# A change to a kernel

A Trainium2 kernel in raw Bass. Each change is traced through the code before it is run; then its result is given, and at the end why.

## The inputs

From the reference program:

~~~python
D_MODEL = 2048
BATCH = 1
SEQ = 256
DEPTH = 1
HEAD_DIM = 128
N_HEADS_FOX = 8
N_HEADS_DIL = 8
DIL_PATTERNS = ((128, 1), (512, 4), (2048, 16))
Q_BLOCK = 128
D_FF = 5632
CONV_WIDTH = 3
EPS = 1e-6
NEG_INF = -1e30
W_FOX = N_HEADS_FOX * HEAD_DIM
W_DIL = N_HEADS_DIL * HEAD_DIM
IN_SPLITS = (W_FOX, W_FOX, W_FOX, N_HEADS_FOX, W_DIL, W_DIL, W_DIL, D_MODEL, D_MODEL)
IN_COLS = sum(IN_SPLITS)
kernel_name = "hybrid_fox_dilated_convffn"
_drawn_inputs = setup_inputs
def setup_inputs(seed: int = 0) -> dict:
    key = jax.random.key(seed)
    ks = jax.random.split(key, 20)
    f32 = jnp.float32
    def nrm(k, shape, scale):
        return jax.random.normal(k, shape, f32) * scale
    return {
        "x": jax.random.normal(ks[0], (BATCH, SEQ, D_MODEL), f32),
        "g_attn": 1.0 + nrm(ks[1], (DEPTH, D_MODEL), 0.02),
        "w_in": nrm(ks[2], (DEPTH, D_MODEL, IN_COLS), D_MODEL ** -0.5),
        "b_forget": 3.0 + nrm(ks[3], (DEPTH, N_HEADS_FOX), 0.5),
        "g_q_fox": 1.0 + nrm(ks[4], (DEPTH, N_HEADS_FOX, HEAD_DIM), 0.02),
        "g_k_fox": 1.0 + nrm(ks[5], (DEPTH, N_HEADS_FOX, HEAD_DIM), 0.02),
        "g_q_dil": 1.0 + nrm(ks[6], (DEPTH, N_HEADS_DIL, HEAD_DIM), 0.02),
        "g_k_dil": 1.0 + nrm(ks[7], (DEPTH, N_HEADS_DIL, HEAD_DIM), 0.02),
        "w_br_fox": nrm(ks[8], (DEPTH, W_FOX, D_MODEL), W_FOX ** -0.5),
        "w_br_dil": nrm(ks[9], (DEPTH, W_DIL, D_MODEL), W_DIL ** -0.5),
        "w_out": nrm(ks[10], (DEPTH, D_MODEL, D_MODEL), D_MODEL ** -0.5),
        "g_ffn": 1.0 + nrm(ks[11], (DEPTH, D_MODEL), 0.02),
        "w_up": nrm(ks[12], (DEPTH, D_MODEL, 2 * D_FF), D_MODEL ** -0.5),
        "w_conv": nrm(ks[13], (DEPTH, CONV_WIDTH, 2 * D_FF), CONV_WIDTH ** -0.5),
        "b_conv": nrm(ks[14], (DEPTH, 2 * D_FF), 0.02),
        "w_down": nrm(ks[15], (DEPTH, D_FF, D_MODEL), D_FF ** -0.5),
    }
def setup_inputs(seed=0):
    import zlib
    import numpy as np
    out = dict(_drawn_inputs(seed))
    spreads = {}
    factors = {'g_attn': 6.108,
     'g_q_fox': 8.0,
     'g_k_fox': 8.0,
     'g_q_dil': 8.0,
     'g_k_dil': 8.0,
     'g_ffn': 3.962,
     'b_conv': 3.969}
    for name, (base, spread) in spreads.items():
        noise = np.random.default_rng([zlib.crc32(name.encode()), seed]).standard_normal(out[name].shape)
        drawn = base * np.exp(spread * noise) if base else spread * noise
        out[name] = __import__('jax').numpy.asarray(drawn.astype(out[name].dtype))
    for name, factor in factors.items():
        out[name] = (out[name] * factor).astype(out[name].dtype)
    return out
~~~

## The kernel

This version passes the check below. Parts that the changes do not touch are left out, as marked.

~~~python
import numpy as np
from contextlib import ExitStack
import concourse.bass as bass
from concourse import mybir
P = 128
SEQ = 256
RT = SEQ // P
DM = 2048
HD = 128
NHEADS = 16
D_FF = 5632
NB = 512
KU = 2
UNIT = KU * NB
UPR = 8
KT = DM // P
# ... lines 17 to 22 left out
BLOCKS = D_FF // NB
CT = NB // P
RING = 6
QU = 2
HK = KU * QU
GATE_UNIT = 24
PAIRS = 7
QK = 3
PLAIN = UPR - 2 * QU
LATE = 4
STEPS = ("P3", "P1", "P7", "P6", "P5", "P2", "P4")
QX = 2 * QU
# ... lines 35 to 42 left out
def uses_before(i, q):
    return (PAIRS + 1 if q < QU else 0) + i - first_block(q)
def added_before(i, q):
    before = 2 * PAIRS + 2 if q < QU else 0
    return before + sum(1 if fourth_by_transfer(b, q) else 2 for b in range(first_block(q), i))
def by_transfer_before(i, q):
    return sum(fourth_by_transfer(b, q) for b in range(first_block(q), i))
def fourth_by_transfer(i, q):
    return i < FULL or i >= WHOLE and q in (0, QX - 1)
# ... lines 52 to 58 left out
    units = []
# ... lines 60 to 75 left out
OUT_UNIT = BR_UNIT + 4 * UPR
def out_units():
# ... lines 78 to 83 left out
    units = third(0) + product("P3") + third(1) + product("P1") + third(2) + product("P7") + product("P6")
    units += plain(0, 0) + product("P5") + plain(0, 1) + plain(1, 0) + product("P2") + plain(0, 2)
    return units + product("P4") + plain(0, 3) + plain(1, 1, 2, 3) + third(*range(3, UPR))
OUTS = out_units()
# ... lines 88 to 90 left out
FF_UNIT = OUT_UNIT + len(OUTS)
GATE_PARTS = ("P3", "P5", "P6")
# ... lines 93 to 104 left out
        unit = GATES[n - GATE_UNIT]
    elif OUT_UNIT <= n < FF_UNIT:
        unit = OUTS[n - OUT_UNIT]
# ... lines 108 to 125 left out
    return (0, 2) if m % 2 else (1, 3)
HEAD_UNITS = [(0, 0), (1, 0), (0, 1), (1, 1)] + [(R, u) for R in range(3) for u in range(UPR) if u > 1 or R == 2]
HEAD_AT = {unit: n for n, unit in enumerate(HEAD_UNITS)}
# ... lines 129 to 134 stand in the diff
        def down(u):
            block = i - 1 if u < LATE else i - 2
            if block < 0 or (i == BLOCKS - 1 and u == LATE - 1):
                return []
            return [("D", block, u)]
        def product(name, of=i):
            return [("S", of, name, q) for q in range(quarters(of))]
# ... lines 142 to 158 left out
        if i >= WHOLE:
            units += product("P3") + down(4) + product("P1") + product("P7") + down(5) + product("P6") + down(6)
            units += down(7) + product("P5") + down(0) + down(1) + product("P2")
            units += product("P4") + down(2) if i == BLOCKS - 1 else down(2) + product("P4") + down(3)
            continue
        units += product("P3") + some("P1", 0) + down(4) + some("P1", 1, 2) + some("P7", 0, 1) + down(5)
        units += some("P7", 2)
        units += product("P6") + down(6) + product("P5") + down(7) + plain(1, 0, 1) + down(0) + down(1)
# ... lines 167 to 178 stand in the diff
SHIFTED = (14, 15)
def seeded(i):
    return 0 <= i < BLOCKS - 2
def seeds_before(i, c):
# ... lines 183 to 188 stand in the diff
    before = raw_use(FF_UNIT - 1)[1] if slot_of(k) < RAW_SLOTS else 0
    return before + sum(slot_of(m) == slot_of(k) for m in range(k + 1))
LAST_OWN = ("P5", "P6", "P3", "P1")
LAST_STEPS = ("P3", "P1", "P6", "P5", "P7")
LAST_AT = {name: len(STEPS) + n + 1 for n, name in enumerate(LAST_STEPS)}
PART_AT = {name: n + 1 for n, name in enumerate(STEPS)}
# ... lines 195 to 198 left out
S_GATT = S_ID + P
S_GFFN = S_GATT + KT
# ... lines 201 to 203 left out
S_WC = S_SEL + 8
# ... lines 205 to 215 left out
def decoder_layer(nc, x, x_t, smalls, consts, w_in, w_fox, w_dil, w_out, w_up, w_down, decay_dram, out):
# ... lines 217 to 224 left out
    out_rows = out.rearrange("b (r p) n -> p (b r) n", p=P)
# ... lines 226 to 228 left out
    with ctx:
        def sb(name, shape, dt=f32):
            return ctx.enter_context(nc.sbuf_tensor(name, shape, dt))
        def sem(name):
            return ctx.enter_context(nc.semaphore(name))
# ... lines 234 to 236 left out
        w_hi = sb("w_hi", [P, RING, KU, NB], f32r)
        w_lo = sb("w_lo", [P, RING, KU, NB], f32r)
# ... lines 239 to 245 left out
        work = sb("work", [P, 8192])
        odd = sb("odd", [P, 3072])
        tmp = sb("tmp", [P, RT, NB])
# ... lines 249 to 252 left out
        wf = sb("wf", [P, 2 * SEQ], f32r)
        st = sb("st", [P, 96])
        acc = ctx.enter_context(nc.psum_tensor("acc", [P, 8, 512], f32))
        bank = [acc[:, i, :] for i in range(8)]
# ... lines 257 to 263 left out
        xr = work[:, 4096:8192].rearrange("p (r n) -> p r n", r=RT)
# ... lines 265 to 280 left out
        silu = work[:, 1024:2048].rearrange("p (j s) -> p j s", j=CT)
# ... lines 282 to 294 left out
        def gate_part(name, kt, parts):
            if name in GATE_PARTS:
                part = parts[:, GATE_PARTS.index(name), kt, :]
                return part[:, 0:P], part[:, P:2 * P]
            if name in ("P1", "P7"):
                part = own[:, ("P1", "P7").index(name), kt, :]
# ... lines 301 to 318 left out
        own_more = own_parts[:, :].rearrange("p (b k s) -> p b k s", b=4, s=2 * P)
        def last_of(name, k):
            if name in LAST_OWN:
                part = own_more[:, LAST_OWN.index(name), k, :]
                return part[:, 0:P], part[:, P:2 * P]
            kt, r = {"P7": (12, 1), "P2": (14, 0), "P4": (14, 1)}[name]
            return actB[:, kt + k, r * P:r * P + P], actB[:, kt + k, SEQ + r * P:SEQ + r * P + P]
        def last_half(name, half):
# ... lines 327 to 332 stand in the diff
            return odd[:, m * HK * P:(m + 1) * HK * P].rearrange("p (k s) -> p k s", k=HK)
        decay_all = work[:, 4096:6144].rearrange("p (h s) -> p h s", s=SEQ)
        decay = work[0:8, 3072:3072 + SEQ]
        key_squares = work[:, 7168:8192].rearrange("p (r n) -> p r n", r=RT)
        key_rows = work[:, 3072:4096].rearrange("p (r n) -> p r n", r=RT)
        def rows_of_heads(nth):
            return key_rows if nth % 2 and nth > 1 else tmp
# ... lines 340 to 365 left out
        x_at = [raw_x[:, q, :] for q in range(QU)] + [raw_at[6], raw_at[4]]
# ... lines 367 to 381 left out
        smalls_in, consts_in, wf_in, x_again, out_done = (
# ... lines 383 to 387 left out
        x_loaded = [sem(f"x_loaded{q}") for q in range(QX)]
        y_loaded = [sem(f"y_loaded{q}") for q in range(QX)]
        x_summed = [sem(f"x_summed{q}") for q in range(QX)]
        y_summed = [sem(f"y_summed{q}") for q in range(QX)]
        hi_done, lo_done, used = sem("hi_done"), sem("lo_done"), sem("unit_used")
# ... lines 393 to 411 left out
        y_added = [sem(f"y_added{q}") for q in range(QX)]
        p1_copied, v_copied, u0_copied, u1_copied = sem("p1_copied"), sem("v_copied"), sem("u0_copied"), sem("u1_copied")
        c11_done, c12_done, c21_done, c22_done = sem("c11_done"), sem("c12_done"), sem("c21_done"), sem("c22_done")
        gate_ready, val_ready, tap2, conv_done, silu_done = (
            sem("gate_ready"), sem("val_ready"), sem("tap2"), sem("conv_done"), sem("silu_done"))
        up_scaled = sem("up_scaled")
        h_made, h_part_hi, h_part_lo = sem("h_made"), sem("h_part_hi"), sem("h_part_lo")
        g_p1, g_v, g_u0, g_u1 = sem("g_p1"), sem("g_v"), sem("g_u0"), sem("g_u1")
        g_c11, g_c12, g_c21, g_c22 = sem("g_c11"), sem("g_c12"), sem("g_c21"), sem("g_c22")
        g_v7, g_sig, kept_hi, kept_lo = (
            sem("g_v7"), sem("g_sig"), sem("kept_hi"), sem("kept_lo"))
        a_ready, a_hi, a_lo, d_added = sem("a_ready"), sem("a_hi"), sem("a_lo"), sem("d_added")
        d_seeded = sem("d_seeded")
        row_max, den_ready, rden_ready, dil_merged, tap1, ss_ready, fa_sum, fa_neg = (
            sem("row_max"), sem("den_ready"), sem("rden_ready"), sem("dil_merged"), sem("tap1"),
# ... lines 427 to 433 stand in the diff
        @block.sync
        def _(sp):
            def load(R, u, col):
# ... lines 437 to 439 left out
                elif n > RAW_SLOTS:
                    sp.wait_ge(lo_done, n - RAW_SLOTS)
# ... lines 442 to 444 left out
            def load_late(n, src):
                if n >= BR_UNIT + RAW_SLOTS:
                    sp.wait_ge(lo_done, n - RAW_SLOTS)
                s = raw_use(n)[0]
                sp.dma_start(raw[:, s, :].rearrange("p (k n) -> p k n", k=KU), src).then_inc(w_loaded[s], 16)
# ... lines 450 to 468 left out
            def load_gate_b11(c, q):
                to = raw_x[:, q, :].rearrange("p (k n) -> p k n", k=KU)
                sp.dma_start(to, pair_tile(0, c, q)).then_inc(x_loaded[q], 16)
            def load_gate_b21(c, q):
                to = raw_x[:, q, :].rearrange("p (k n) -> p k n", k=KU)
                sp.dma_start(to, pair_tile(0, c, QU + q)).then_inc(x_loaded[q], 16)
# ... lines 475 to 479 left out
            def load_b11(i, q):
                sp.dma_start(x_at[q], up_tile(0, i, first_pair(q))).then_inc(x_loaded[q], 16)
            def load_b21(i, q):
                sp.dma_start(x_at[q], up_tile(0, i, second_pair(q))).then_inc(x_loaded[q], 16)
            def load_b22(i, q):
                sp.dma_start(y_at[q], up_tile(1, i, second_pair(q))).then_inc(y_loaded[q], 16)
            def load_unit(unit):
                s = slot_of(LOAD_AT[unit])
                to = raw_at[s]
                if unit[0] == "U":
# ... lines 490 to 495 stand in the diff
                    to = to.rearrange("p (k n) -> p k n", k=KU)
                sp.dma_start(to, src).then_inc(w_loaded[s], 16)
            for u in range(UPR):
# ... lines 499 to 513 left out
            sp.dma_start(xr[:, 0, :], x_rows[:, 0, :]).then_inc(x_in[0], 16)
            for u in range(2, UPR):
                load(1, u, 1024)
                if u == 3:
                    sp.dma_start(xr[:, 1, :], x_rows[:, 1, :]).then_inc(x_in[1], 16)
# ... lines 519 to 558 left out
            def load_out(k):
                unit = OUT_LOADS[k]
                if unit[0] == "G":
                    _, c, side, j = unit
                    src = pair_tile(side, c, 2 * QU + j)
                else:
                    src = pair_tile(2, PAIRS, unit[1])
                s = raw_use(OUT_AT[unit])[0]
                sp.dma_start(raw[:, s, :].rearrange("p (k n) -> p k n", k=KU), src).then_inc(w_loaded[s], 16)
            for k in range(RAW_SLOTS):
                sp.wait_ge(lo_done, OUT_UNIT - RAW_SLOTS + k)
                load_out(k)
            for n, unit in enumerate(OUTS, OUT_UNIT):
                if unit[0] != "H":
                    k = OUT_LOAD_AT[unit] + RAW_SLOTS
                    if k < len(OUT_LOADS):
                        sp.wait_ge(lo_done, n)
# ... lines 576 to 578 left out
                if name == "P5":
                    sp.wait_ge(lo_done, n)
                    load_gate_b21(c, q)
                elif name == "P2":
                    sp.wait_ge(y_added[q], 2 * c + 2)
                    load_b11(0, q)
                elif name == "P4":
                    sp.wait_ge(lo_done, n)
                    load_b22(0, q)
            sp.wait_ge(o_lo, NHEADS)
            for k in range(2):
                load_unit(LOADS[k])
# ... lines 591 to 597 stand in the diff
                        sp.wait_ge(lo_done, n)
                        load_unit(LOADS[k])
                    continue
                _, i, name, q = unit
                if unit == ("S", 1, "P6", 0):
                    sp.wait_ge(lo_done, n)
                    for k in SHIFTED:
                        load_unit(LOADS[next_in_slot(k)])
                if name == "P5":
                    sp.wait_ge(lo_done, n)
                    load_b21(i, q)
                elif name == "P2" and i + 1 < BLOCKS:
                    if fourth_by_transfer(i, q):
                        sp.wait_ge(lo_done, n)
                    else:
                        sp.wait_ge(y_added[q], added_before(i, q) + 2)
                    load_b11(i + 1, q)
                    if i == FULL - 1 and q == QU - 1:
                        sp.wait_ge(part_lo, len(STEPS))
                        load_b11(FULL, QU)
# ... lines 618 to 623 stand in the diff
                    if i == FULL - 1 and q == QU - 1:
                        sp.wait_ge(more_lo, len(STEPS))
                        load_b22(FULL, QU)
# ... lines 627 to 641 stand in the diff
                    for k, kt in enumerate(kts):
                        a_h = act[:, kt, r * P:(r + 1) * P]
                        a_l = act[:, kt, SEQ + r * P:SEQ + (r + 1) * P]
                        o = banks[r][:, :]
                        nc.tensor.matmul(o, lhsT=a_h, rhs=w_hi[:, s, k, :], start=first and k == 0, stop=False,
                                         skip_group_check=onto_seed)
                        nc.tensor.matmul(o, lhsT=a_h, rhs=w_lo[:, s, k, :], start=False, stop=False,
# ... lines 649 to 656 stand in the diff
                s = n % RING
                for r in rows:
                    o = (o0, o1)[r]
                    if r == 1 and u0_wait:
                        pe.wait_ge(u0_copied, u0_wait)
                    for k, kt in enumerate(kts):
                        a_h = act[:, kt, r * P:(r + 1) * P]
                        a_l = act[:, kt, SEQ + r * P:SEQ + (r + 1) * P]
                        nc.tensor.matmul(o, lhsT=a_h, rhs=w_hi[:, s, k, :], start=False, stop=False,
                                         skip_group_check=True)
                        nc.tensor.matmul(o, lhsT=a_h, rhs=w_lo[:, s, k, :], start=False, stop=False,
                                         skip_group_check=True)
                        mm = nc.tensor.matmul(o, lhsT=a_l, rhs=w_hi[:, s, k, :], start=False,
                                              stop=kt == KT - 1, skip_group_check=True)
                if 1 in rows:
                    mm.then_inc(used, 1)
            def product_unit(n, name, q, o, first, last):
                pe.wait_ge(lo_done, n)
                s = n % RING
                for k in range(KU):
                    if q == QX - 1:
                        a_h, a_l = last_of(name, k)
                    else:
                        part = part_of(name)[:, KU * q + k, :] if q < QU else more_of(name)[:, k, :]
                        a_h, a_l = part[:, 0:P], part[:, P:2 * P]
                    nc.tensor.matmul(o, lhsT=a_h, rhs=w_hi[:, s, k, :], start=first and k == 0, stop=False,
                                     skip_group_check=True)
                    nc.tensor.matmul(o, lhsT=a_h, rhs=w_lo[:, s, k, :], start=False, stop=False,
                                     skip_group_check=True)
                    mm = nc.tensor.matmul(o, lhsT=a_l, rhs=w_hi[:, s, k, :], start=False, stop=last and k == KU - 1,
                                          skip_group_check=True)
# ... lines 688 to 1016 left out
            def product(n, i, name, q):
                if q == 0:
# ... lines 1019 to 1028 left out
                    elif name == "P6":
                        pe.wait_ge(p1_copied, i + 1)
                    elif name == "P5":
                        pe.wait_ge(v_copied, i + 1)
                    elif name == "P2":
                        pe.wait_ge(p1_copied, i + 1)
# ... lines 1035 to 1042 left out
                o = bank[{"P3": 1, "P1": 0, "P7": 3, "P6": 0, "P5": 0, "P2": 2, "P4": 3}[name]][:, :]
                product_unit(n, name, q, o, q == 0 and name in ("P3", "P1", "P7"), q == quarters(i) - 1)
            def plain_up(n, i, side, j, rows=(0, 1)):
                if i == 0 and side == 1 and j % 2 == 0:
                    pe.wait_ge(plain_lo, j // 2 + 1)
                kt = KU * (2 * quarters(i) + j)
                o0, o1 = (bank[1], bank[0]) if side else (bank[2], bank[3])
                act = actA if kt < 3 * CT else actB
# ... lines 1051 to 1057 stand in the diff
                if u == 0:
                    pe.wait_ge(a_lo, i + 1)
                if u % 2 == 0:
                    if i == BLOCKS - 2 and c == 2:
                        pe.wait_ge(c12_done, BLOCKS)
# ... lines 1063 to 1081 stand in the diff
                        turn_val(BLOCKS - 1)
                    elif unit[2] == LATE and unit[1] < BLOCKS - 2:
                        turn_val(unit[1] + 1)
                    continue
                if unit[0] == "U":
# ... lines 1087 to 1112 left out
        def _(act):
            def high(n):
                if n >= UNITS:
                    return
                if pair_product(n):
                    _, c, name, q = pair_product(n)
                    src = raw_x[:, q, :] if name in ("P1", "P5", "P2") else raw_y[:, q, :]
                    if name == "P1":
                        act.wait_ge(x_loaded[q], 16 * (2 * c + 1))
                    elif name == "P5":
                        act.wait_ge(x_summed[q], 16 * (c + 1))
                    elif name == "P2":
                        act.wait_ge(x_loaded[q], 16 * (2 * c + 2))
# ... lines 1126 to 1129 left out
                    elif name == "P6":
                        act.wait_ge(y_added[q], 2 * c + 1)
                    else:
                        act.wait_ge(y_added[q], 2 * c + 2)
                elif n < FF_UNIT:
# ... lines 1135 to 1144 stand in the diff
                    blocks = uses_before(i, q)
                    y_sums = blocks + by_transfer_before(i, q)
                    if name == "P1":
                        act.wait_ge(x_loaded[q], 16 * (2 * blocks + 1))
                    elif name == "P5":
                        act.wait_ge(x_summed[q], 16 * (blocks + 1))
                    elif name == "P2":
                        act.wait_ge(x_loaded[q], 16 * (2 * blocks + 2))
# ... lines 1153 to 1156 left out
                    elif name == "P6":
                        act.wait_ge(y_added[q], added_before(i, q) + 1)
                    elif not fourth_by_transfer(i, q):
                        act.wait_ge(y_added[q], added_before(i, q) + 2)
                    else:
                        act.wait_ge(y_summed[q], 16 * (y_sums + 2))
                if n >= RING:
                    act.wait_ge(used, n - RING + 1)
# ... lines 1165 to 1294 left out
            for slot in range(3 * UPR):
# ... lines 1296 to 1302 left out
                if slot in (8, 15, 23):
                    R = (8, 15, 23).index(slot)
# ... lines 1305 to 1532 left out
            def running_sum(n, unit):
# ... lines 1534 to 1554 left out
                elif unit == ("S", i, "P2", QX - 1) and i >= WHOLE:
                    act.wait_ge(used, n + 1)
                    act.wait_ge(val_ready, i)
                    nc.scalar.activation(val[0], bank[2][:, :], ACT.Copy, scale=xrs2[:, 0:1]).then_inc(c11_done, 1)
                elif unit == ("U", i, 0, plain_units(i) - 1):
# ... lines 1560 to 1562 left out
                    nc.scalar.activation(val[0], bank[2][:, :], ACT.Copy, scale=xrs2[:, 0:1]).then_inc(c11_done, 1)
                elif unit == ("U", i, 1, plain_units(i) - 1):
# ... lines 1565 to 1567 left out
                    nc.scalar.activation(gate[1], bank[0][:, :], ACT.Copy, scale=xrs2[:, 1:2]).then_inc(u1_copied, 1)
            def seed_down(i, c):
# ... lines 1570 to 1572 left out
                else:
                    act.wait_ge(d_added, 8 * i + 2 * c)
                nc.scalar.activation(acc[:, 5:7, :], xr[:, :, c * NB:(c + 1) * NB], ACT.Copy).then_inc(d_seeded, 1)
            def down_out(n, unit):
                kind, i = unit[0], unit[1]
                if kind != "D" or unit[2] % 2 == 0:
                    return
                c = unit[2] // 2
                if seeded(i):
                    act.wait_ge(used, n + 1)
                    nc.scalar.activation(xr[:, :, c * NB:(c + 1) * NB], acc[:, 5:7, :], ACT.Copy).then_inc(d_added, RT)
# ... lines 1584 to 1592 stand in the diff
                    x2t_copy(3, bank[4:6])
                    plain_high(3)
                elif unit == ("S", 1, "P7", 1):
                    newest_tap(0, 1)
                elif unit == ("S", 1, "P5", QU - 1):
                    hidden_high(0)
                if unit == ("S", 1, "P6", 1):
                    high(n - 1 + RING)
                if unit != ("S", 1, "P6", 0):
                    high(n + RING)
                if unit == ("S", 0, "P5", QU - 1):
                    x2_squares(3)
# ... lines 1605 to 1610 stand in the diff
                    elif unit == ("D", BLOCKS - 2, LATE):
                        hidden_high(BLOCKS - 1)
                    elif unit[2] == 6 and unit[1] < BLOCKS - 2:
# ... lines 1614 to 1616 left out
                    elif unit == ("D", FULL - 1, 3):
# ... lines 1618 to 1664 left out
        def _(dve):
            def low(n):
                if n >= UNITS:
                    return
                pair = pair_product(n)
                if pair:
                    _, c, name, q = pair
# ... lines 1672 to 1691 stand in the diff
                dve.wait_ge(scores, h + 1)
                parts = ((0, P), (P, 3 * P))
                if dil:
                    nc.vector.tensor_tensor(prob[:, :], bank[4][:, 0:3 * P], bias[:, :], ALU.add).then_inc(biased, 1)
                    dve.wait_ge(biased, h - 7)
                for i, (a, b) in enumerate(parts):
                    if dil:
                        t = nc.vector.reduce_max(mx[:, i:i + 1], prob[:, a:b], AX.X)
                    else:
                        t = nc.vector.tensor_tensor_reduce(out=prob[:, a:b], in0=bank[4][:, a:b], in1=bias[:, a:b],
                                                           scale=1.0, scalar=-3.0e38, op0=ALU.add, op1=ALU.max,
# ... lines 1703 to 1705 left out
                nc.vector.tensor_scalar(nmx, mx, -1.0, None, ALU.mult).then_inc(maxed, 1)
                dve.wait_ge(exped, h + 1)
                if dil:
                    for i, (a, b) in enumerate(parts):
                        t = nc.vector.tensor_tensor_reduce(out=prob[:, a:b], in0=prob[:, a:b], in1=count[:, a:b],
                                                           scale=1.0, scalar=0.0, op0=ALU.mult, op1=ALU.add,
# ... lines 1712 to 1731 left out
            def scaled_low(dst_src, kt, bank_half, gains, done):
                dst, src = dst_src
# ... lines 1734 to 1736 left out
            def part_low(name):
                dve.wait_ge(part_hi, PART_AT[name])
                hi, lo, part = part_of(name)[:, :, 0:P].bitcast(f32), part_of(name)[:, :, P:2 * P], fp32_part[name]
# ... lines 1740 to 2088 left out
            def x2_norm():
                dve.wait_ge(x2_sq, 8)
                nc.vector.tensor_reduce(out=xss, in_=ssp.rearrange("p (r c) -> p r c", r=RT), axis=AX.X,
                                        op=ALU.add).then_inc(sums_x, 1)
                dve.wait_ge(sums_x, 3)
                nc.vector.tensor_scalar(xms, xss, 1.0 / DM, EPS, ALU.mult, ALU.add).then_inc(ms_x, 1)
            def older_tap(i, side, tap):
# ... lines 2096 to 2107 left out
                t.then_inc(tap1 if tap else conv_done, 1)
            def hidden(i):
                dve.wait_ge(silu_done, i + 1)
                dve.wait_ge(conv_done, 2 * i + 2)
                nc.vector.tensor_tensor(silu, conv, silu, ALU.mult).then_inc(a_ready, 1)
            def hidden_low(i):
                dve.wait_ge(a_hi, i + 1)
                nc.vector.tensor_tensor(hidden_of(i)[:, :, SEQ:2 * SEQ], silu, hidden_of(i)[:, :, 0:SEQ].bitcast(f32),
# ... lines 2116 to 2132 stand in the diff
                nc.vector.scalar_tensor_tensor(out=part, in0=o, scalar=scale, in1=part, op0=ALU.mult, op1=ALU.add)\
                    .then_inc(done, 1)
            def empty_banks(n, unit):
                kind, i = unit[0], unit[1]
                if kind == "D" and unit[2] % 2 == 1:
                    if not seeded(i):
                        add_down(n, i, unit[2] // 2)
                    if unit[2] == 1 and FULL <= i + 1 < BLOCKS:
                        dve.wait_ge(u1_copied, i + 2)
                        result(bank[3][:, :], nrs2[:, 1:2], gate[1], c22_done)
                elif unit == ("D", i, 0) and WHOLE <= i + 1 < BLOCKS:
                    dve.wait_ge(u0_copied, i + 2)
                    result(bank[1][:, :], xrs2[:, 0:1], gate[0], c12_done)
                elif unit == ("S", i, "P4", QX - 1) and i >= WHOLE:
                    dve.wait_ge(used, n + 1)
                    dve.wait_ge(v_copied, i + 1)
                    result(bank[3][:, :], xrs2[:, 1:2], val[1], c21_done)
                elif unit == ("D", i, 0) and 0 < i + 1 < FULL:
                    dve.wait_ge(u1_copied, i + 2)
                    result(bank[3][:, :], nrs2[:, 1:2], gate[1], c22_done)
                elif unit == ("U", i, 1, plain_units(i) - 1):
                    dve.wait_ge(used, n + 1)
                    dve.wait_ge(u0_copied, i + 1)
                    dve.wait_ge(up_scaled, 1)
                    result(bank[1][:, :], xrs2[:, 0:1], gate[0], c12_done)
                    if i == 0:
                        dve.wait_ge(u1_copied, 1)
                        dve.wait_ge(nrs_ready, 1)
                        result(bank[3][:, :], nrs2[:, 1:2], gate[1], c22_done)
                elif unit == ("U", 0, 0, 2) or unit == ("U", i, 0, plain_units(i) - 1) and i:
                    dve.wait_ge(used, AT["U", i, 0, plain_units(i) - 1] + 1)
                    dve.wait_ge(v_copied, i + 1)
                    dve.wait_ge(up_scaled, 2)
# ... lines 2166 to 2178 stand in the diff
                        older_tap(BLOCKS - 1, 1, 1)
                        older_tap(BLOCKS - 1, 1, 0)
                        hidden(BLOCKS - 1)
                    elif i == BLOCKS - 2 and u == LATE:
# ... lines 2183 to 2240 left out
        def _(pool):
# ... lines 2242 to 2310 left out
            def add_tile(side, i, kt_pair, to, done):
                nc.gpsimd.dma_start(to, w_up[1 - side, i, kt_pair, :, :], accum_op=ALU.add).then_inc(done, 16)
            for n, unit in enumerate(FFN, FF_UNIT):
# ... lines 2314 to 2316 left out
                if name == "P3":
                    pool.wait_ge(lo_done, n)
                    add_tile(1, i, first_pair(q), y_at[q], y_summed[q])
                elif name == "P7":
                    pool.wait_ge(y_added[q], added_before(i, q) + 1)
                    add_tile(1, i, first_pair(q), x_at[q], x_summed[q])
                elif name == "P6" and fourth_by_transfer(i, q):
                    pool.wait_ge(lo_done, n)
                    add_tile(0, i, second_pair(q), y_at[q], y_summed[q])
# ... lines 2326 to 2331 stand in the diff
    c[:, C_U:C_U + P] = i <= s
    c[:, C_M:C_M + P] = 1.0
    for n, d in enumerate((i - s, i - s + P, i - s)):
        at = slice(n * P, (n + 1) * P)
# ... lines 2336 to 2340 left out
def kernel(x, g_attn, w_in, b_forget, g_q_fox, g_k_fox, g_q_dil, g_k_dil, w_br_fox, w_br_dil, w_out, g_ffn,
# ... lines 2342 to 2344 left out
    def tiles(v):
# ... lines 2346 to 2359 left out
    up = np.ascontiguousarray(np.asarray(w_up)[0].reshape(UPR, KU, P, 2, BLOCKS, NB).transpose(3, 4, 0, 2, 1, 5))
    up = up.reshape(2, BLOCKS, UPR, P, UNIT)
# ... lines 2362 to 2374 left out
~~~

## The check

Each version is built for the chip and then run in the instruction-level simulator with its race detector on. The run must end, and the outputs must be finite and agree with the reference within bounds. A version can fail by a data race, a semaphore race, a deadlock, NaN or inf, wrong values, a read of memory that it has not written, or a refusal by the build. The simulator fills memory that was never written with NaN and refuses most reads of bytes that still belong to an earlier tile.

## Change 1, to the kernel above

~~~diff
--- before.py
+++ after.py
@@ -129,6 +129,13 @@
 ROUND_BANKS = ((2, 3), (0, 1), (2, 3))
 PAIR_LOADS_AT = {14: (1, 0), 17: (1, 1), 20: (0, 0), 23: (0, 1)}
 OUT_BANKS = {"P3": 3, "P1": 0, "P7": 2, "P6": 0, "P5": 0, "P2": 1, "P4": 2}
+TAIL_STEPS = ("P1", "P7", "P6", "P5", "P2", "P4", "P3")
+TAIL_BANKS = {"P1": 4, "P6": 4, "P5": 4, "P7": 7, "P4": 7, "P2": 2, "P3": 5}
+TAIL_TILE = {"P1": 4, "P2": 5, "P3": 7}
+TAIL_SUMS = {"P4": (0, (7, 6, 4, 5)), "P6": (1, (7, 6, 4)), "P7": (2, (7, 6)), "P5": (3, (4, 6))}
+TAIL_PARTS = ("P1", "P7", "P6", "P5", "P3")
+TAIL_MADE = {"P5": 13, "P6": 14, "P7": 15, "P3": 16}
+TAIL_STORES = ((0, 0), (1, 0), (0, 1), (1, 1), (1, 3), (0, 2), (1, 2), (0, 3))
 def ffn_units():
     units = []
     for i in range(BLOCKS):
@@ -167,12 +174,13 @@
         units += some("P2", 0, 1) + some("P4", 0, 1) + some("P2", 2) + some("P4", 2)
         units += plain(0, 0) + down(2) + plain(0, 1) + down(3)
     units += [("D", BLOCKS - 2, u) for u in range(LATE - 1, UPR)]
-    units += [("D", BLOCKS - 1, u) for u in range(UPR)]
+    units += [("D", BLOCKS - 1, u) for u in range(LATE)]
+    units += [("T", BLOCKS - 1, name) for name in TAIL_STEPS]
     return units
 FFN = ffn_units()
 AT = {unit: FF_UNIT + m for m, unit in enumerate(FFN)}
 UNITS = FF_UNIT + len(FFN)
-LOADS = [unit for unit in FFN if unit[0] != "S"]
+LOADS = [unit for unit in FFN if unit[0] in ("U", "D", "O") or unit[0] == "T" and unit[2] in TAIL_TILE]
 LOAD_AT = {unit: m for m, unit in enumerate(LOADS)}
 FIRST_SLOTS = (8, 9, 0, 1, 2, 3)
 SLOTS = 10
@@ -183,6 +191,10 @@
     return 4 * i + c
 def slot_of(k):
     return FIRST_SLOTS[k % len(FIRST_SLOTS)]
+def tail_sum_loads(q):
+    return 2 * uses_before(BLOCKS, q) + 1
+def tail_sum_adds(q):
+    return uses_before(BLOCKS, q) + next(len(tiles) - 1 for at, tiles in TAIL_SUMS.values() if at == q)
 def next_in_slot(k):
     return next((m for m in range(k + 1, len(LOADS)) if slot_of(m) == slot_of(k)), len(LOADS))
 def load_count(k):
@@ -327,6 +339,15 @@
             if name in LAST_OWN:
                 return own_more[:, LAST_OWN.index(name), :, half * P:half * P + P]
             return actB[:, 12:14, half * SEQ + P:half * SEQ + 2 * P]
+        def tail_part(name):
+            if name == "P7":
+                return wf[:, :].rearrange("p (k s) -> p k s", k=KU)
+            return own_more[:, LAST_OWN.index(name), :, :]
+        t11, t21 = silu[:, 0:2, 0:P], silu[:, 0:2, P:SEQ]
+        t12, t22 = silu[:, 2:4, 0:P], silu[:, 2:4, P:SEQ]
+        def tail_sum(m):
+            return work[:, m * KU * P:(m + 1) * KU * P].rearrange("p (k s) -> p k s", k=KU)
+        fp32_tail = {"P1": t11, "P5": tail_sum(0), "P6": tail_sum(1), "P7": tail_sum(2), "P3": tail_sum(3)}
         def hidden_of(i):
             return actA[:, 2 * CT:3 * CT, :] if i % 2 else actA[:, 3 * CT:4 * CT, :]
         def sum_at(m):
@@ -427,7 +448,7 @@
             sem("ss_ready"), sem("fa_sum"), sem("fa_neg"))
         decay_rows = [sem(f"decay_rows{m}") for m in range(4)]
         decay_summed, decay_out, decay_kept = sem("decay_summed"), sem("decay_out"), sem("decay_kept")
-        biased, slope_now, warm, row0_done = sem("biased"), sem("slope_now"), sem("warm"), sem("row0_done")
+        biased, slope_now, warm = sem("biased"), sem("slope_now"), sem("warm")
         block = ctx.enter_context(nc.Block())
         def prepared(h):
             return 2 * (h + 1) if h < 8 else 16 + h - 7
@@ -490,6 +511,8 @@
                     src = up_tile(unit[2], unit[1], 2 * quarters(unit[1]) + unit[3])
                 elif unit[0] == "D":
                     src = w_down[unit[1], unit[2], :, :]
+                elif unit[0] == "T":
+                    src = w_down[unit[1], TAIL_TILE[unit[2]], :, :]
                 else:
                     _, c, u = unit
                     src = w_out_v[:, KU * u:KU * u + KU, NB * c:NB * c + NB]
@@ -591,7 +614,12 @@
             for k in range(RAW_SLOTS):
                 sp.wait_ge(lo_done, FF_UNIT - RAW_SLOTS + k)
                 load_unit(LOADS[2 + k])
+            def load_tail_base(q):
+                base = next(tiles[0] for at, tiles in TAIL_SUMS.values() if at == q)
+                sp.dma_start(x_at[q], w_down[BLOCKS - 1, base, :, :]).then_inc(x_loaded[q], 16)
             for n, unit in enumerate(FFN, FF_UNIT):
+                if unit[0] == "T" and unit[2] not in TAIL_TILE:
+                    continue
                 if unit[0] != "S":
                     k = next_in_slot(LOAD_AT[unit])
                     if k < len(LOADS) and LOAD_AT[unit] not in SHIFTED:
@@ -618,6 +646,12 @@
                     elif i == WHOLE - 1 and q == QX - 2:
                         sp.wait_ge(more_lo, LAST_AT["P5"])
                         load_b11(WHOLE, QX - 1)
+                elif name == "P2":
+                    if fourth_by_transfer(i, q):
+                        sp.wait_ge(lo_done, n)
+                    else:
+                        sp.wait_ge(y_added[q], added_before(i, q) + 2)
+                    load_tail_base(q)
                 elif name == "P4" and i + 1 < BLOCKS:
                     sp.wait_ge(lo_done, n)
                     load_b22(i + 1, q)
@@ -627,15 +661,14 @@
                     elif i == WHOLE - 1 and q == QX - 2:
                         sp.wait_ge(more_lo, LAST_AT["P5"])
                         load_b22(WHOLE, QX - 1)
-            for c in range(4):
-                for r in range(RT):
-                    sp.wait_ge(d_added, 8 * (BLOCKS - 1) + 2 * c + r + 1)
-                    sp.dma_start(out_rows[:, r, c * NB:(c + 1) * NB], xr[:, r, c * NB:(c + 1) * NB])\
-                        .then_inc(out_done, 16)
+            for m, (r, c) in enumerate(TAIL_STORES):
+                sp.wait_ge(d_added, 8 * (BLOCKS - 1) + m + 1)
+                sp.dma_start(out_rows[:, r, c * NB:(c + 1) * NB], xr[:, r, c * NB:(c + 1) * NB])\
+                    .then_inc(out_done, 16)
             sp.wait_ge(out_done, 16 * 4 * RT)
         @block.tensor
         def _(pe):
-            def rows_unit(n, act, kts, banks, first, last, row0=None, onto_seed=False):
+            def rows_unit(n, act, kts, banks, first, last, onto_seed=False):
                 pe.wait_ge(lo_done, n)
                 s = n % RING
                 for r in range(RT):
@@ -649,8 +682,6 @@
                                          skip_group_check=onto_seed)
                         mm = nc.tensor.matmul(o, lhsT=a_l, rhs=w_hi[:, s, k, :], start=False,
                                               stop=last and k == KU - 1, skip_group_check=onto_seed)
-                    if row0 is not None and r == 0:
-                        mm.then_inc(row0, 1)
                 mm.then_inc(used, 1)
             def plain_unit(n, act, kts, o0, o1, u0_wait, rows=(0, 1)):
                 pe.wait_ge(lo_done, n)
@@ -1051,7 +1082,7 @@
                 plain_unit(n, act, (kt, kt + 1), o0[:, :], o1[:, :], i + 1 if side and j == 0 else 0, rows)
             def down_pair(i, c):
                 at = 4 * (i - BLOCKS + 2) + c
-                pairs = {2: (0, 1), 3: (2, 3), 4: (5, 6), 5: (0, 1), 6: (2, 3), 7: (4, 7)}.get(at, (5, 6))
+                pairs = {2: (0, 1), 3: (2, 3), 4: (5, 6), 5: (0, 1)}.get(at, (5, 6))
                 return bank[pairs[0]], bank[pairs[1]]
             def down_unit(n, i, u):
                 c = u // 2
@@ -1063,19 +1094,51 @@
                         pe.wait_ge(u1_copied, BLOCKS)
                     elif i == BLOCKS - 2 and c == 3:
                         pe.wait_ge(c21_done, BLOCKS)
-                    elif i == BLOCKS - 1 and c < 3:
+                    elif i == BLOCKS - 1:
                         pe.wait_ge(d_added, 8 * i - 4 + 2 * c)
-                    elif i == BLOCKS - 1:
-                        pe.wait_ge(conv_done, 2 * BLOCKS)
                     elif seeded(i):
                         pe.wait_ge(d_seeded, seeds_before(i, c) + 1)
                     elif i or c:
                         pe.wait_ge(d_added, 8 * i + 2 * c)
-                last = i == BLOCKS - 1 and u == UPR - 1
                 k = KU * (u % 2)
                 rows_unit(n, hidden_of(i), (k, k + 1), down_pair(i, c), u % 2 == 0 and not seeded(i), u % 2 == 1,
-                          row0_done if last else None, seeded(i))
+                          seeded(i))
+            def tail_product(n, name):
+                if name == "P1":
+                    pe.wait_ge(conv_done, 2 * BLOCKS)
+                elif name == "P6" or name == "P2":
+                    pe.wait_ge(p1_copied, BLOCKS + 1)
+                elif name == "P5":
+                    pe.wait_ge(g_v, PAIRS + 2)
+                elif name == "P4":
+                    pe.wait_ge(g_v7, PAIRS + 2)
+                elif name == "P3":
+                    pe.wait_ge(d_seeded, seeds_before(BLOCKS - 2, 0) + 1)
+                if name in TAIL_PARTS:
+                    pe.wait_ge(h_part_lo, 8 + TAIL_PARTS.index(name) + 1)
+                pe.wait_ge(lo_done, n)
+                o = bank[TAIL_BANKS[name]]
+                s = n % RING
+                for k in range(KU):
+                    if name in TAIL_PARTS:
+                        part = tail_part(name)[:, k, :]
+                        a_h, a_l = part[:, 0:P], part[:, P:2 * P]
+                    else:
+                        kt, at = KU + k, P if name == "P4" else 0
+                        a_h = hidden_of(BLOCKS - 1)[:, kt, at:at + P]
+                        a_l = hidden_of(BLOCKS - 1)[:, kt, SEQ + at:SEQ + at + P]
+                    first = name in ("P1", "P7") and k == 0
+                    nc.tensor.matmul(o, lhsT=a_h, rhs=w_hi[:, s, k, :], start=first, stop=False,
+                                     skip_group_check=True)
+                    nc.tensor.matmul(o, lhsT=a_h, rhs=w_lo[:, s, k, :], start=False, stop=False,
+                                     skip_group_check=True)
+                    mm = nc.tensor.matmul(o, lhsT=a_l, rhs=w_hi[:, s, k, :], start=False, stop=k == KU - 1,
+                                          skip_group_check=True)
+                mm.then_inc(used, 1)
             for n, unit in enumerate(FFN, FF_UNIT):
+                if unit[0] == "T":
+                    tail_product(n, unit[2])
+                    continue
                 if unit[0] == "D":
                     down_unit(n, unit[1], unit[2])
                     if unit == ("D", BLOCKS - 2, LATE - 1):
@@ -1135,10 +1198,14 @@
                     s, loads = raw_use(n)
                     src = raw[:, s, :]
                     act.wait_ge(w_loaded[s], 16 * loads)
-                elif FFN[n - FF_UNIT][0] != "S":
+                elif FFN[n - FF_UNIT] in LOAD_AT:
                     k = LOAD_AT[FFN[n - FF_UNIT]]
                     src = raw_at[slot_of(k)]
                     act.wait_ge(w_loaded[slot_of(k)], 16 * load_count(k))
+                elif FFN[n - FF_UNIT][0] == "T":
+                    q = TAIL_SUMS[FFN[n - FF_UNIT][2]][0]
+                    src = x_at[q]
+                    act.wait_ge(x_summed[q], 16 * tail_sum_adds(q))
                 else:
                     _, i, name, q = FFN[n - FF_UNIT]
                     src = (x_at if name in ("P1", "P5", "P2") else y_at)[q]
@@ -1584,9 +1651,30 @@
                 following = (i, c + 1) if c < 3 else (i + 1, 0)
                 if seeded(following[0]):
                     seed_down(*following)
+            def tail_high(name):
+                if name == "P1":
+                    act.wait_ge(a_ready, BLOCKS)
+                else:
+                    act.wait_ge(h_made, TAIL_MADE[name])
+                nc.scalar.activation(tail_part(name)[:, :, 0:P], fp32_tail[name], ACT.Copy,
+                                     scale=-1.0 if name == "P1" else 1.0).then_inc(h_part_hi, 1)
+            def tail_copy(n, name):
+                act.wait_ge(used, n + 1)
+                if name == "P1":
+                    act.wait_ge(d_added, 8 * (BLOCKS - 1))
+                    nc.scalar.activation(bank[2], bank[4], ACT.Copy, scale=-1.0).then_inc(p1_copied, 1)
+                elif name == "P7":
+                    nc.scalar.activation(tmp[:, 1, :], bank[7], ACT.Copy).then_inc(g_v7, 1)
+                elif name == "P5":
+                    act.wait_ge(d_seeded, seeds_before(BLOCKS - 2, 0) + 1)
+                    nc.scalar.activation(xr[:, 0, 3 * NB:], bank[4], ACT.Copy).then_inc(g_u0, 1)
+                else:
+                    nc.scalar.activation(tmp[:, 0, :], bank[4], ACT.Copy, scale=-1.0).then_inc(g_v, 1)
             for n, unit in enumerate(FFN, FF_UNIT):
                 running_sum(n, unit)
                 down_out(n, unit)
+                if unit[0] == "T" and unit[2] in ("P1", "P7", "P6", "P5"):
+                    tail_copy(n, unit[2])
                 if unit == ("U", 1, 1, 0):
                     seed_down(0, 0)
                 if unit == ("S", 0, "P5", QU - 1):
@@ -1605,6 +1693,14 @@
                 elif unit == ("U", 0, 1, 0):
                     act.wait_ge(warm, 2)
                     nc.scalar.activation(st[:, 91:92], st[:, 90:91], ACT.Silu)
+                if unit == ("D", BLOCKS - 1, 2):
+                    act.wait_ge(d_added, 8 * (BLOCKS - 1) + 2)
+                    nc.scalar.activation(bank[5], xr[:, 0, 3 * NB:], ACT.Copy).then_inc(d_seeded, 1)
+                elif unit == ("D", BLOCKS - 1, 0):
+                    for part in TAIL_PARTS:
+                        tail_high(part)
+                if unit[0] == "T":
+                    continue
                 if unit[0] == "D":
                     if unit == ("D", BLOCKS - 2, LATE - 1):
                         newest_tap(BLOCKS - 1, 1)
@@ -1672,20 +1768,21 @@
                     src = raw_x[:, q, :] if name in ("P1", "P5", "P2") else raw_y[:, q, :]
                 elif n < FF_UNIT:
                     src = raw[:, raw_use(n)[0], :]
-                elif FFN[n - FF_UNIT][0] != "S":
+                elif FFN[n - FF_UNIT] in LOAD_AT:
                     src = raw_at[slot_of(LOAD_AT[FFN[n - FF_UNIT]])]
+                elif FFN[n - FF_UNIT][0] == "T":
+                    src = x_at[TAIL_SUMS[FFN[n - FF_UNIT][2]][0]]
                 else:
                     _, i, name, q = FFN[n - FF_UNIT]
                     src = (x_at if name in ("P1", "P5", "P2") else y_at)[q]
                 dve.wait_ge(hi_done, n)
                 nc.vector.tensor_tensor(w_lo[:, n % RING, :, :], src.rearrange("p (k n) -> p k n", k=KU),
                                         w_hi[:, n % RING, :, :].bitcast(f32), ALU.subtract).then_inc(lo_done, 1)
-                if (pair and name == "P2"
-                        or n >= FF_UNIT and FFN[n - FF_UNIT][2] == "P2" and not fourth_by_transfer(i, q)):
+                up = n >= FF_UNIT and FFN[n - FF_UNIT][0] == "S"
+                if pair and name == "P2" or up and name == "P2" and not fourth_by_transfer(i, q):
                     dve.wait_ge(lo_done, n)
                     nc.vector.tensor_tensor(y_at[q], y_at[q], x_at[q], ALU.add).then_inc(y_added[q], 1)
-                elif (n >= FF_UNIT and FFN[n - FF_UNIT][2] == "P7"
-                      or pair and name == "P7"):
+                elif (pair or up) and name == "P7":
                     dve.wait_ge(lo_done, n)
                     nc.vector.tensor_tensor(y_at[q], y_at[q], x_at[q], ALU.add).then_inc(y_added[q], 1)
             def softmax_head(h, bias, dil):
@@ -2116,17 +2213,11 @@
                                         ALU.subtract).then_inc(a_lo, 1)
             def down_banks(i, c):
                 at = 4 * (i - BLOCKS + 2) + c
-                pairs = {2: (0, 1), 3: (2, 3), 4: (5, 6), 5: (0, 1), 6: (2, 3), 7: (4, 7)}.get(at, (5, 6))
+                pairs = {2: (0, 1), 3: (2, 3), 4: (5, 6), 5: (0, 1)}.get(at, (5, 6))
                 return bank[pairs[0]], bank[pairs[1]]
             def add_down(n, i, c):
-                row0 = i == BLOCKS - 1 and c == 3
-                if row0:
-                    dve.wait_ge(row0_done, 1)
-                else:
-                    dve.wait_ge(used, n + 1)
+                dve.wait_ge(used, n + 1)
                 for r in range(RT):
-                    if row0 and r == 1:
-                        dve.wait_ge(used, n + 1)
                     part = xr[:, r, c * NB:(c + 1) * NB]
                     nc.vector.tensor_tensor(part, down_banks(i, c)[r][:, :], part, ALU.add).then_inc(d_added, 1)
             def result(o, scale, part, done):
@@ -2166,13 +2257,72 @@
                     result(bank[3][:, :], xrs2[:, 1:2], val[1], c21_done)
                 elif unit == ("O", 3, UPR - 1):
                     add_x2(n, 3, bank[6:8])
+            def make_tail():
+                n1, n2, s3, n4 = (fp32_tail[name] for name in ("P5", "P6", "P7", "P3"))
+                dve.wait_ge(a_ready, BLOCKS)
+                nc.vector.tensor_tensor(n1, t21, t22, ALU.subtract).then_inc(h_made, 1)
+                dve.wait_ge(h_made, TAIL_MADE["P5"])
+                nc.vector.tensor_tensor(n2, t11, n1, ALU.subtract).then_inc(h_made, 1)
+                nc.vector.tensor_tensor(s3, t11, t21, ALU.subtract).then_inc(h_made, 1)
+                dve.wait_ge(h_made, TAIL_MADE["P7"])
+                nc.vector.tensor_tensor(n4, t12, n2, ALU.subtract).then_inc(h_made, 1)
+            def tail_low(name):
+                dve.wait_ge(h_part_hi, 12 + TAIL_PARTS.index(name) + 1)
+                part = tail_part(name)
+                hi, lo = part[:, :, 0:P].bitcast(f32), part[:, :, P:2 * P]
+                if name == "P1":
+                    nc.vector.scalar_tensor_tensor(out=lo, in0=fp32_tail[name], scalar=-1.0, in1=hi, op0=ALU.mult,
+                                                   op1=ALU.subtract).then_inc(h_part_lo, 1)
+                else:
+                    nc.vector.tensor_tensor(lo, fp32_tail[name], hi, ALU.subtract).then_inc(h_part_lo, 1)
+            def tail_rows(r, side):
+                return xr[:, r, (2 + side) * NB:(3 + side) * NB]
+            def tail_sums(n, name):
+                if name == "P7":
+                    dve.wait_ge(g_v7, PAIRS + 2)
+                    dve.wait_ge(d_added, 8 * (BLOCKS - 1))
+                    nc.vector.tensor_tensor(tail_rows(1, 1), tail_rows(1, 1), tmp[:, 1, :], ALU.subtract)\
+                        .then_inc(g_u1, 1)
+                elif name == "P6":
+                    dve.wait_ge(g_v, PAIRS + 2)
+                    nc.vector.tensor_tensor(tail_rows(1, 0), tail_rows(1, 0), tmp[:, 0, :], ALU.add).then_inc(g_c21, 1)
+                elif name == "P5":
+                    dve.wait_ge(used, n + 1)
+                    dve.wait_ge(g_u1, PAIRS + 2)
+                    nc.vector.tensor_tensor(tail_rows(1, 1), bank[4], tail_rows(1, 1), ALU.add).then_inc(d_added, 1)
+                elif name == "P2":
+                    dve.wait_ge(used, n + 1)
+                    nc.vector.tensor_tensor(tail_rows(0, 0), bank[2], tail_rows(0, 0), ALU.add).then_inc(d_added, 1)
+                elif name == "P4":
+                    dve.wait_ge(used, n + 1)
+                    dve.wait_ge(g_c21, PAIRS + 2)
+                    nc.vector.tensor_tensor(tail_rows(1, 0), bank[7], tail_rows(1, 0), ALU.add).then_inc(d_added, 1)
+                elif name == "P3":
+                    dve.wait_ge(used, n + 1)
+                    dve.wait_ge(g_u0, PAIRS + 2)
+                    nc.vector.tensor_tensor(tail_rows(0, 1), bank[5], tail_rows(0, 1), ALU.add).then_inc(d_added, 1)
             for n, unit in enumerate(FFN, FF_UNIT):
-                empty_banks(n, unit)
+                last_adds = unit[0] == "D" and unit[1] == BLOCKS - 1
+                if not last_adds:
+                    empty_banks(n, unit)
                 if unit == ("S", 0, "P5", QU - 1):
                     plain_low(3)
                 elif unit == ("S", 1, "P5", QU - 1):
                     hidden_low(0)
                 low(n + RING)
+                if unit == ("D", BLOCKS - 2, UPR - 1):
+                    make_tail()
+                elif unit == ("D", BLOCKS - 1, 0):
+                    for part in ("P1", "P7", "P6"):
+                        tail_low(part)
+                elif unit == ("D", BLOCKS - 1, 1):
+                    for part in ("P5", "P3"):
+                        tail_low(part)
+                if last_adds:
+                    empty_banks(n, unit)
+                if unit[0] == "T":
+                    tail_sums(n, unit[2])
+                    continue
                 if unit[0] == "D":
                     _, i, u = unit
                     if i == BLOCKS - 2 and u == LATE - 1:
@@ -2326,6 +2476,16 @@
                     if i == 0 and q == QU - 1:
                         pool.wait_ge(ms_x, 2)
                         nc.gpsimd.tensor_tensor(xrs2, xms, mhalf[:, 0:2], ALU.pow).then_inc(rs_x, 1)
+            for more in range(3):
+                for q, tiles in TAIL_SUMS.values():
+                    if more + 1 >= len(tiles):
+                        continue
+                    if more:
+                        pool.wait_ge(x_summed[q], 16 * (uses_before(BLOCKS, q) + more))
+                    else:
+                        pool.wait_ge(x_loaded[q], 16 * tail_sum_loads(q))
+                    nc.gpsimd.dma_start(x_at[q], w_down[BLOCKS - 1, tiles[more + 1], :, :], accum_op=ALU.add)\
+                        .then_inc(x_summed[q], 16)
 def _constants():
     c = np.zeros((P, C_N), np.float32)
     i, s = np.arange(P)[:, None], np.arange(P)[None, :]
~~~

### Trace

1. Hunks in order.
- The constants name seven T products, their banks (4, 7, 2, 5), tiles 4/5/7, four weight sums on x_at[0..3], and the store order.
- `ffn_units` drops D(10,4..7) and adds seven T units. `LOADS` keeps T units P1, P2, P3. `tail_sum_loads` and `tail_sum_adds` are new.
- `tail_part` (wf, own_more), the t slices of silu and `tail_sum` (work 0:1024) are new; `row0_done` goes.
- sync: T loads, `load_tail_base` and the store order. tensor: `tail_product`. scalar: `tail_high`, `tail_copy`, a bank 5 seed. vector: `make_tail`, `tail_low`, `tail_sums`, a moved `empty_banks`. gpsimd: accumulating DMAs.

2. Is the algebra right? D_FF/NB gives BLOCKS = 11. Tiles 4,5,6,7 are B11,B21,B12,B22.
- Left operands: n1=A21-A22, n2=A11-n1, s3=A11-A21, n4=A12-n2.
- Bank 4 after P1 is -A11B11, and after P6 it is U = n2(B22+B12+B11)-A11B11. After P5, n1(B11+B12) is added.
- C12 = U+P5+n4B22 reduces to A11B12+A12B22.
- C21 = -U+P7+A22(sum of four) reduces to A21B11+A22B21.
- C22 = U+P5-P7 reduces to A21B12+A22B22.
- C11: bank 2 gets -(-A11B11), then P2 adds A12B21.
The signs hold with purely additive weight sums.

3. Do the start=False products add where they should?
- Bank 2 was last written by D(9,6..7), pair (2,3); bank 5 by D(10,0..1), pair (5,6). By the Trainium skill's PSUM page, ScalarE writes leave has_written alone, so both stay set and P2 and P3 add onto the ScalarE data.
- P1 and P7 start banks 4 and 7 afresh. P6, P5 and P4 continue there. Values are sound.

4. Bank handovers.
- Bank 2: the P1 copy waits `d_added, 8 * (BLOCKS - 1)` = 80, so block 9's column 3 is drained. P2 waits p1_copied 12.
- Bank 5: the seed waits d_added 82, after D(10,1) is drained. P3 waits the 37th seed.
- Bank 4: P1 waits conv_done 22; P6 waits p1_copied; P5 waits g_v 9, after the P6 copy.
- Bank 7: P4 waits g_v7 9, after the P7 copy. Each write by the tensor engine is ordered after its readers.

5. The weight sums.
- The last block's P2 falls to the new `elif name == "P2"`, with the same guards as load_b11. For q=0,3 it waits lo_done n; for q=1,2 it waits the second y_added, after the vector read of x_at[q].
- x_loaded becomes 16*(2*uses+1), exactly what gpsimd waits on.
- gpsimd rounds: more=0 issues four adds, more=1 issues P4 and P6, more=2 only P4. Each later add waits the former's x_summed, as an accumulating DMA on the same bytes requires. `tail_sum_adds` gives uses+3, +2, +1, +1 for q=0..3, and `high` waits for it.

6. Ring and loads. Around the end the order is D(9,3..7), D(10,0..3), P1, P7, P6, P5, P2, P4, P3.
- LOADS skips P7, P6, P5, P4. P1's slot predecessor is D(9,6), P2's is D(9,7), P3's is D(10,0), all long since lowered.
- `low` now tests `up` before matching "P7" or "P2", so T units add nothing to y_at.

7. Operand buffers. Scalar iteration D(10,0) runs high(P6) first, which waits for D(10,0) in `used`; the own_more readers are therefore finished before `tail_high` writes.
- make_tail waits a_ready 11, then h_made 13 and 15 for dependent results.
- The occupants of work 0:1024 and late users of wf are left out, as are the increments behind baselines h_made 12, h_part_hi 12, h_part_lo 8 and the g_* counts of 8.

8. A deadlock? Vector at D(10,0) runs low(P6), then three tail_lows. Scalar at D(10,0) has issued high(P6) and all five tail_highs by then.
- Scalar at D(10,2) waits d_added 82; vector reaches that add at D(10,1) after low(P5), whose high was issued at scalar's D(10,1).
- The tensor engine's P6 waits for scalar's P1 copy, which needs only P1 and d_added 80. No cycle appears.

9. Output rows. d_added after 84 rises by P5 (1,3), P2 (0,2), P4 (1,2), P3 (0,3), matching the tail of TAIL_STORES. xr[:,0,3NB:] is overwritten at P5 only after the seed read it, and P3's add waits g_u0 9.

10. Simultaneous readers of one bank. At P7 and P6 only scalar reads bank 7 or 4; vector uses tmp after g_v7 or g_v. At P5 the scalar lines are `act.wait_ge(used, n + 1)`, a wait for the seed, then `activation(xr[:, 0, 3 * NB:], bank[4], ...)`.
- The vector lines are `dve.wait_ge(used, n + 1)`, `dve.wait_ge(g_u1, PAIRS + 2)`, then `tensor_tensor(tail_rows(1, 1), bank[4], ...)`.
- g_u1 is vector's own P7 result, and the seed is old. Does anything order the two? Vector does not wait for g_u0 9 before this read, and scalar waits on nothing vector does after it. Both are released by the same `used` count.

11. Is read against read harmful? The Trainium skill's PSUM page says two engines on one bank and quadrant collide, ScalarE read with VectorE read included, with wrong reader data and PSUM_COLLISION. Both reads span 128 partitions and 512 columns of bank 4, so all four quadrants overlap. This is a bank conflict that no semaphore closes.

12. Weighing. Algebra, accumulation, weight sums, ring and stores close on printed lines, apart from the left-out baselines. The one open place is T P5, where scalar and vector read bank 4 on the same release. The forecast is a PSUM bank conflict there; the doubt is whether the detector counts two reads.

Verdict before the run: it fails with a data race (chance of passing: 42 in 100).

### Result

The version failed with a data race.

~~~text
PsumBankConflict: PSUM bank conflict (core 0): DVE READ(acc) and the earlier Activation READ(acc) both use PSUM bank 4, partitions 0-31, and nothing orders them: the earlier instruction is Activation instruction #1180 and engine DVE is only synchronized with Activation instructions through #1179.
Prior Instruction I-11016 : ACT Activation wait:S[d_seeded]>=37 out=[dt.float32@work_set+5632:[[8192, 128], [1, 512]]] in=[dt.float32@acc_set+2048:[[4096, 128], [1, 512]], 0, 1, 0] func=ActivationFunctionType.Copy  update:S[g_u0]++1
Current Instruction I-13572 : DVE TensorTensor wait:S[g_u1]>=9 out=[dt.float32@work_set+7680:[[8192, 128], [1, 512]]] in=[dt.float32@acc_set+2048:[[4096, 128], [1, 512]], dt.float32@work_set+7680:[[8192, 128], [1, 512]]] op=AluOpType.add  update:S[d_added]++1
~~~

## Trying a fix

Steps 10 and 11 found this fault: Activation instruction #1180, waiting d_seeded 37 and raising g_u0, and the DVE add waiting g_u1 9 both read bank 4 at P5. DVE is synchronized only through #1179. It needs g_u0 9 before that read.

~~~diff
--- before.py
+++ after.py
@@ -2290,4 +2290,5 @@
                     dve.wait_ge(used, n + 1)
                     dve.wait_ge(g_u1, PAIRS + 2)
+                    dve.wait_ge(g_u0, PAIRS + 2)
                     nc.vector.tensor_tensor(tail_rows(1, 1), bank[4], tail_rows(1, 1), ALU.add).then_inc(d_added, 1)
                 elif name == "P2":
~~~

The wait on g_u0 puts the vector read of bank 4 after the scalar copy. That copy needs only P5 in `used` and the seed, which waits d_added 82, so no cycle forms with the vector add. The count 9 is the one P3 already waits for. The other tail banks have one reader at a time. The doubt is a second fault in left-out occupants of `work` or `wf`, or in a baseline count; that weighs little. Chance of passing: 88 in 100.

The patched version passed the check.

The patched version passed the check; it was not run on a chip. The wait on `g_u0` cures the fault and gives up the overlap of the two bank 4 reads. The kept `used` wait is redundant, since the copy itself follows `used`. Besides its own two waits, that copy also follows ScalarE's earlier program. The printed tail lines show no other place to mend.

## Why change 1 failed

The deciding rule is that two engines' reads of one bank and quadrant conflict, as the Trainium skill's PSUM page states; a wait on the matmul that wrote the bank orders neither read against the other. Before the change VectorE alone drained banks 4 and 7 for the last column, in `add_down`. A run on a chip would be harmed if the reads overlap: the page measured PSUM_COLLISION and wrong reader data for this pair.

The trace in hindsight. The forecast was right. Step 10 decided it by asking what orders the two bank 4 readers and finding only the shared `used` count; step 11 supplied the rule. The result settles the doubt in step 12, "whether the detector counts two reads": it does. The patched version's pass also shows no failure in the simulator from the left-out baselines that step 7 named: h_made 12, h_part_hi 12, h_part_lo 8 and the g_* counts of 8. Recounted and standing: d_added 80, 82 and 84, seed 37, and x_summed targets of uses+3, +2, +1, +1. Step 8 says that the P1 copy "needs only P1 and d_added 80". That is not all: in ScalarE's program the copy also follows the bank 5 seed at D(10,2), which waits d_added 82. VectorE makes that count at D(10,1), before any T unit, so no cycle appears from it either. The deciding steps 10 and 11 hold.

To carry over. When a change lets two of TensorE, ScalarE and VectorE access one PSUM bank in the same 32-partition quadrant, two reads included, check that something orders one access after the other's completion. A shared wait on the matmul that wrote the bank does not order two readers against each other.
